# A change to a kernel

A Trainium2 kernel in raw Bass. Each change is traced through the code before it is run; then its result is given, and at the end why.

## The inputs

From the reference program:

~~~python
D_MODEL = 1024
BATCH = 1
SEQ = 512
DEPTH = 2
F32 = jnp.float32
GRID_W = 64
HEAD_DIM = 64
BRANCH_WIDTH = 256
N_BRANCHES = 4
LN_EPS = 1e-5
RMS_EPS = 1e-6
HY_WIDTH = 256
HY_ORDER = 2
HY_POS_EMB = 33
HY_FILT_HID = 64
HY_TARGET = 1e-2
HY_SHORT_DECAY_PCT = 0.3
HY_LONG_DECAY_PCT = 1.5
DIL_GROUPS = ((128, 1), (512, 4), (2048, 16))
DIL_N_GROUPS = 3
DIL_HEADS_PER_GROUP = 4
DIL_N_HEADS = DIL_N_GROUPS * DIL_HEADS_PER_GROUP
DIL_WIDTH = DIL_N_HEADS * HEAD_DIM
DIL_BLOCK = 128
S5_WIDTH = 256
S5_GROUP = 16
S5_N_GROUPS = S5_WIDTH // S5_GROUP
S5_STATE = 64
S5_DT_MIN = 1e-3
S5_DT_MAX = 1e-1
GQA_HEADS = 4
GQA_KV_HEADS = 2
GQA_WIDTH = GQA_HEADS * HEAD_DIM
GQA_KV_WIDTH = GQA_KV_HEADS * HEAD_DIM
GQA_BLOCK = 128
ROPE_THETA = 10000.0
IN_SPLITS = (3 * HY_WIDTH, 3 * DIL_WIDTH, S5_WIDTH, GQA_WIDTH, GQA_KV_WIDTH, GQA_KV_WIDTH, N_BRANCHES * D_MODEL)
N_IN = sum(IN_SPLITS)
N_EXPERTS = 16
EC_CAPACITY = 2
EXPERT_FF = 1024
DN_ALPHA = (2 * DEPTH) ** 0.25
~~~

The reference program's inputs, by name, type and shape:

~~~text
x: float32 [1, 512, 1024]
ln_in_g: float32 [1024]
ln_in_b: float32 [1024]
w_in: float32 [2, 1024, 7936]
hy_conv_w: float32 [2, 3, 768]
hy_conv_b: float32 [2, 768]
hy_w1: float32 [2, 33, 64]
hy_b1: float32 [2, 64]
hy_w2: float32 [2, 64, 64]
hy_b2: float32 [2, 64]
hy_w3: float32 [2, 64, 1024]
hy_freq: float32 [2, 2, 64]
hy_bias: float32 [2, 2, 256]
s5_lam_re: float32 [2, 2, 16, 64]
s5_lam_im: float32 [2, 2, 16, 64]
s5_log_dt: float32 [2, 2, 16]
s5_b_re: float32 [2, 2, 16, 64, 16]
s5_b_im: float32 [2, 2, 16, 64, 16]
s5_c_re: float32 [2, 2, 16, 16, 64]
s5_c_im: float32 [2, 2, 16, 16, 64]
s5_d: float32 [2, 256]
s5_glu_w: float32 [2, 256, 256]
s5_glu_b: float32 [2, 256]
gqa_q_norm: float32 [2, 64]
gqa_k_norm: float32 [2, 64]
w_branch: float32 [2, 4, 256, 1024]
w_out: float32 [2, 1024, 1024]
ln1_g: float32 [2, 1024]
ln1_b: float32 [2, 1024]
router_w: float32 [2, 1024, 16]
exp_w_gate: float32 [2, 16, 1024, 1024]
exp_w_up: float32 [2, 16, 1024, 1024]
exp_w_down: float32 [2, 16, 1024, 1024]
ln2_g: float32 [2, 1024]
ln2_b: float32 [2, 1024]
~~~

## The kernel

This version passes the check below. Parts that the changes do not touch are left out, as marked.

~~~python
import math
from contextlib import ExitStack
import numpy as np
import concourse.bass as bass
from concourse import mybir
F32 = mybir.dt.float32
F32R = mybir.dt.float32r
ALU = mybir.AluOpType
ACT = mybir.ActivationFunctionType
AX = mybir.AxisListType
P = 128
SEQ, DM, DEPTH = 512, 1024, 2
NT = SEQ // P
ND = DM // P
HD = 64
HYW, S5W = 256, 256
DILH, GROUPS, SLOTS = 12, 3, 4
# ... lines 18 to 20 left out
CW = 256
# ... lines 22 to 27 left out
FIRST_CHUNKS = [S50, GQ0, GK0, HY0, HY0 + 1, HY0 + 2]
SECOND_CHUNKS = list(range(DQ0, S50))
BRANCHES = [0, 2, 1, 3]
GATE_CHUNKS = [GATE0 + 4 * b + q for b in BRANCHES for q in range(4)]
RING = 4
SLOTS_E = 8
WB = 2
SPLIT_CHUNKS = SECOND_CHUNKS + GATE_CHUNKS
OUT_CHUNKS = DM // CW
N_FIRST, N_SECOND, N_GATE = len(FIRST_CHUNKS), len(SECOND_CHUNKS), len(GATE_CHUNKS)
PER_LAYER = N_FIRST + N_SECOND + N_GATE + OUT_CHUNKS
# ... lines 39 to 84 left out
        self.eng, self.sem, self.n = eng, sem, 0
# ... lines 86 to 108 left out
for _step, _i in FIRST_STEPS:
    UNIT_NAMES += {
        "mlp": [("mlp", _i)],
        "filter": [("filter", _i, 0), ("filter", _i, 1)],
        "norm": [("norm",)],
        "spectrum": [("spectrum", _i, 0), ("spectrum", _i, 1)],
        "nyquist": [("nyquist",)],
        "tokens": [("tokens", _i)],
        "forward": [("forward", _i, f) for f in range(NT)],
        "back": [("back", _i, c) for c in range(2)],
# ... lines 119 to 121 left out
SECOND_STEPS = [("split", 0), ("split", 1)] + [("halves", _c) for _c in range(ND)] + [("table", 8), ("rms", 0)]
# ... lines 123 to 132 left out
SECOND_STEPS += [("project", 8), ("output", 15), ("values", 8), ("split", 2 * N_SECOND), ("split", 2 * N_SECOND + 1), ("gelu", 0), ("glu", 0), ("glu", 1)]
HEADS = [g * SLOTS + s for s in range(SLOTS) for g in range(GROUPS)]
UNITS = []
for _n in range(DILH + GQH):
    UNITS += [(_n, None)] if _n < DILH and HEADS[_n] >= SLOTS else [(_n, _b) for _b in range(NT)]
N_UNITS = len(UNITS)
UNITS_BY = [sum(1 for _u in UNITS if _u[0] <= _n) for _n in range(DILH + GQH)]
N_DIL = UNITS_BY[DILH - 1]
GATE_UNITS = [_w for _w in range(2, N_DIL - 2) if _w % 3 != 0] + list(range(N_DIL + 1, N_UNITS, 2))
ATTEND_STEPS = []
for _w in range(N_UNITS + 2):
    if _w < N_UNITS:
        ATTEND_STEPS.append(("scores", _w))
    if _w < 2:
        ATTEND_STEPS += [("move", 2 * _w), ("move", 2 * _w + 1)]
    if _w in GATE_UNITS:
        _g = GATE_UNITS.index(_w)
        ATTEND_STEPS += [("gate", _g), ("split", _g + 2)]
    if 1 <= _w <= N_UNITS:
        ATTEND_STEPS.append(("turn", _w - 1))
    if _w >= 2:
        ATTEND_STEPS.append(("mix", _w - 2))
        _n = UNITS[_w - 2][0]
        if _n < DILH and _n % GROUPS == GROUPS - 1:
            ATTEND_STEPS.append(("combine", _n // GROUPS))
    if _w == N_DIL + 4:
        ATTEND_STEPS += [("features", (1, 0)), ("features", (1, 1))]
_gates = len(GATE_UNITS)
for _i in range(_gates, 2 * N_GATE):
# ... lines 162 to 167 stand in the diff
    g = {k: np.asarray(v) for k, v in inputs.items()}
    L = DEPTH
    d = {k: g[k] for k in ("ln_in_g", "ln_in_b", "w_in", "hy_w1", "hy_w2", "hy_w3", "w_branch", "w_out",
                           "ln1_g", "ln1_b", "router_w", "exp_w_gate", "exp_w_up", "exp_w_down", "ln2_g", "ln2_b")}
    d["x"] = g["x"][0]
    cols = lambda a: a.reshape(L, -1, P).transpose(0, 2, 1)
    d["hy_cols"] = np.stack([g["hy_freq"][:, 0], g["hy_freq"][:, 1], g["hy_b1"], g["hy_b2"]], -1)
    d["hy_conv"] = np.stack([cols(g["hy_conv_w"][:, 0]), cols(g["hy_conv_w"][:, 1]), cols(g["hy_conv_w"][:, 2]),
                             cols(g["hy_conv_b"])], -1)
    d["hy_bias_row"] = g["hy_bias"].reshape(L, 512)
    d["s5_dcol"] = cols(g["s5_d"])
    d["s5_glu_bcol"] = cols(g["s5_glu_b"])
    d["s5_glu_w"] = g["s5_glu_w"]
    tiles = lambda a: a.reshape(L, 2, 2, 4, P).transpose(0, 4, 2, 1, 3).reshape(L, P, S5_TILES)
    dt = np.repeat(g["s5_log_dt"][..., None], HD, axis=-1)
    d["s5_par"] = np.stack([tiles(g["s5_lam_re"]), tiles(g["s5_lam_im"]), tiles(dt)], 2).transpose(0, 1, 2, 3)
    bt = np.zeros((L, S5_TILES, P, 2, P), np.float32)
    ct = np.zeros((L, P, 2, S5_TILES, 32), np.float32)
    for part, (b, c) in enumerate(((g["s5_b_re"], g["s5_c_re"]), (g["s5_b_im"], g["s5_c_im"]))):
        for n in range(S5_TILES):
            jc, dr, jj = n // 8, n % 8 // 4, n % 4
# ... lines 189 to 195 left out
def build(nc, A, out, stage=99, depth=DEPTH):
    ctx = ExitStack()
    sems = []
    def sem(name):
        s = ctx.enter_context(nc.semaphore(name))
        sems.append(s)
        return s
    K = 1024
    class Area:
        def __init__(self, base, end):
            self.base, self.end = base, end
        def take(self, name, shape, dtype=F32):
            n = (4 * int(np.prod(shape[1:])) + 31) // 32 * 32
            a = nc.alloc_sbuf_tensor_at(name, shape, dtype, offset=FLOOR + self.base)
            self.base += n
            assert self.base <= self.end, (name, self.base, self.end)
            return a
    FLOOR = (nc.sbuf_base + 31) // 32 * 32
    END = 207 * K
    assert FLOOR + END <= nc.sbuf_usable_end
    m = Area(0, END)
    hT = m.take("hT", [P, ND, SEQ])
    ring = m.take("ring", [P, RING, ND, CW])
    ident = m.take("ident", [P, P])
    y_at = m.base
# ... lines 221 to 233 left out
    base = m.base
# ... lines 235 to 247 left out
    s5_end = m.base
# ... lines 249 to 254 left out
    z0_at = m.base
    z0 = m.take("z0", [P, NT, HYW])
    x1 = m.take("x1", [P, NT, HYW])
    share = m.base
    m = Area(z0_at, share)
# ... lines 260 to 262 left out
    m = Area(share, END)
# ... lines 264 to 274 left out
    m = Area(share, END)
# ... lines 276 to 278 left out
    prod = nc.alloc_sbuf_tensor_at("prod", [P, 4, NT, HYW], F32, offset=FLOOR + share)
    assert m.base <= END
    m = Area(s5_end, END - 8 * K)
# ... lines 282 to 285 left out
    kg = m.take("kg", [P, SEQ])
    attend_at = m.base
    gnorm = m.take("gnorm", [P, 6 * HD])
    rcos = m.take("rcos", [P, NT, HD])
    rsin = m.take("rsin", [P, NT, HD])
    gluw = m.take("gluw", [P, 2, S5W])
    glub = m.take("glub", [P, 2])
    ra_at = m.base
    ra = m.take("ra", [P, NT, 6 * HD])
    rb = m.take("rb", [P, NT, 6 * HD])
    vt = m.take("vt", [P, 2, SEQ])
    m = Area(ra_at, END - 8 * K)
    zg = m.take("zg", [P, 2, SEQ])
    zs = m.take("zs", [P, 2, SEQ])
    m = Area(0, 16 * K)
    h_lower = m.take("h_lower", [P, ND, SEQ], F32R)
    h_upper0 = Area(END - 8 * K, END).take("h_upper0", [P, ND // 2, SEQ], F32R)
    h_upper1 = Area(y_at + 8 * K, y_at + 16 * K).take("h_upper1", [P, ND // 2, SEQ], F32R)
    m = Area(16 * K, 48 * K)
    graw = m.take("graw", [P, 2, ND, CW])
    gsplit = m.take("gsplit", [P, 2, 2, ND, P], F32R)
# ... lines 307 to 313 stand in the diff
    m = Area(attend_at, END - 8 * K)
    pT = m.take("pT", [P, 2, SEQ])
    wb = m.take("wb", [P, WB, 2, CW])
    th = m.take("th", [P, 2, SEQ])
    term = m.take("term", [P, SEQ])
    yt = m.take("yt", [P, NT, 256])
    obuf = m.take("obuf", [P, 3, 4, HD])
    low = m.take("low", [P, 64])
    ssum = m.take("ssum", [P, 64])
# ... lines 323 to 328 stand in the diff
    accx = m.take("accx", [P, NT, DM])
    ering = [m.take(f"ering{i}", [P, 4, DM]) for i in range(6)]
    ering.append(nc.alloc_sbuf_tensor_at("ering6", [P, 4, DM], F32, offset=FLOOR))
    ering.append(nc.alloc_sbuf_tensor_at("ering7", [P, 4, DM], F32, offset=FLOOR + y_at))
    lng = m.take("lng", [P, DM])
    lnb = m.take("lnb", [P, DM])
    lnst = m.take("lnst", [P, NT, 12])
    lnmv = m.take("lnmv", [P, NT, 2])
    lnrs = m.take("lnrs", [P, NT])
    lnsh = m.take("lnsh", [P, NT])
    rmax = m.take("rmax", [P, NT])
    rw = m.take("rw", [P, ND, NE])
    m = Area(y_at, y_at + 16 * K)
    affT = m.take("affT", [NE, SEQ])
    work = m.take("work", [NE, SEQ])
    gt = m.take("gt", [NE, SEQ])
    eq = m.take("eq", [NE, SEQ])
    top8 = m.take("top8", [NE, 8])
    left = m.take("left", [NE, 1])
    m = Area(16 * K, 48 * K)
    xs = m.take("xs", [P, ND, P])
# ... lines 350 to 357 left out
    acc = ctx.enter_context(nc.psum_tensor("acc", [P, 2, 512], F32))
    pair = ctx.enter_context(nc.psum_tensor("pair", [P, 2, 512], F32))
# ... lines 360 to 362 left out
    acc_full, acc_free = sem("acc_full"), sem("acc_free")
# ... lines 364 to 381 left out
    glu_in = sem("glu_in")
    rms_sum = sem("rms_sum")
    rms_root = sem("rms_root")
    rope_done = sem("rope_done")
    heads_full = sem("heads_full")
    heads_free = sem("heads_free")
    glu_z = sem("glu_z")
    glu_full = sem("glu_full")
    glu_gate = sem("glu_gate")
    glu_out = sem("glu_out")
    low_done = sem("low_done")
    exp_done = sem("exp_done")
    turn_full = sem("turn_full")
    turn_out = sem("turn_out")
    mix_full = sem("mix_full")
    score_full = sem("score_full")
    comb_arg = sem("comb_arg")
    comb_exp = sem("comb_exp")
    gate_out = sem("gate_out")
    side_full = sem("side_full")
    side_free = sem("side_free")
# ... lines 403 to 408 stand in the diff
             self.stored) = self.all = [sem(name + n) for n in ("_loaded", "_var", "_root", "_scale", "_normed",
                                                                "_product", "_out", "_full", "_free", "_stored")]
    norm_1, norm_2 = Norm("norm_1"), Norm("norm_2")
    dve_link5 = sem("dve_link5")
    x_in = sem("x_in")
    consts = sem("consts")
    rw_in = sem("rw_in")
    route_full = sem("route_full")
    route_arg = sem("route_arg")
    route_exp = sem("route_exp")
    route_soft = sem("route_soft")
    route_turned = sem("route_turned")
    aff_out = sem("aff_out")
    pos_ready = sem("pos_ready")
    pos_turned = sem("pos_turned")
    pos_out = sem("pos_out")
    slots_in = sem("slots_in")
    gather_full = sem("gather_full")
    xs_out = sem("xs_out")
    pgT_full = sem("pgT_full")
    pgT_out = sem("pgT_out")
    spread_full = sem("spread_full")
    spread_free = sem("spread_free")
    hid_out = sem("hid_out")
    silu_out = sem("silu_out")
    oute_out = sem("oute_out")
    hidT_full = sem("hidT_full")
    hidT_out = sem("hidT_out")
    chosen = sem("chosen")
    b_in = [sem(f"b_in{i}") for i in range(2)]
    far_in = [sem(f"far_in{i}") for i in range(2)]
# ... lines 440 to 449 stand in the diff
                                                    spread_free, hid_out, silu_out, oute_out, hidT_full, hidT_out, chosen]
    C = A["const"]
    def chunk_arrived(eng, n):
        eng.wait_ge(ring_in[n % RING], 16 * (n // RING + 1))
    def b_load(sp, l, n):
        if n >= 2:
            sp.wait_ge(bu_full, n - 1)
        sp.dma_start(bT[:, n % 2], A["s5_b"][l, n]).then_inc(b_in[n % 2], 16)
    def ring_loads(sp, l, first, count):
        for n in range(first, first + count):
            if n >= RING:
                sp.wait_ge(acc_full, 2 * (n - RING + 1))
            src = A["w_in"][l].rearrange("(c p) n -> p c n", p=P)[:, :, FIRST_CHUNKS[n] * CW:(FIRST_CHUNKS[n] + 1) * CW]
            sp.dma_start(ring[:, n % RING], src).then_inc(ring_in[n % RING], 16)
    def raw_load(sp, l, m):
        if m < 2:
            last = max(n for n in range(N_FIRST) if n % RING == m)
            sp.wait_ge(acc_full, 2 * last + 2)
        else:
            sp.wait_ge(split_low, 2 * (m - 2) + 2)
        c = SPLIT_CHUNKS[m]
        src = A["w_in"][l].rearrange("(c p) n -> p c n", p=P)[:, :, c * CW:(c + 1) * CW]
        sp.dma_start(graw[:, m % 2], src).then_inc(graw_in[m % 2], 16)
    def raw_half(g):
        return graw[:, g // 2 % 2, :, g % 2 * P:(g % 2 + 1) * P]
    def split_upper(act, g):
        act.wait_ge(graw_in[g // 2 % 2], 16 * (g // 4 + 1))
        if g >= 2:
            act.wait_ge(acc_full, 2 * N_FIRST + g - 1)
        act.activation(gsplit[:, g % 2, 0], raw_half(g), ACT.Copy).then_inc(split_up, 1)
    def split_lower(eng, g):
        eng.wait_ge(split_up, g + 1)
        eng.tensor_tensor(gsplit[:, g % 2, 1], raw_half(g), gsplit[:, g % 2, 0], ALU.subtract).then_inc(split_low, 1)
    def three_passes(pe, out_, a, b, first, last):
        pe.matmul(out_, a[0], b[0], start=first, stop=False)
        pe.matmul(out_, a[0], b[1], start=False, stop=False)
        return pe.matmul(out_, a[1], b[0], start=False, stop=last)
    def split_features(pe, g, uppers):
        for c in range(ND):
            if g == 0:
                pe.wait_ge(halves_low, c + 1)
            w = [gsplit[:, g % 2, part, c, :] for part in range(2)]
# ... lines 492 to 504 stand in the diff
                           start=(c == 0), stop=(c == ND - 1))
        return mm
    def project_tokens(pe, n, j):
        for q in range(2):
            t = 2 * j + q
            for c in range(ND):
                mm = pe.matmul(acc[:, j, q * CW:(q + 1) * CW], hT[:, c, t * P:(t + 1) * P],
                               ring[:, n % RING, c, :], start=(c == 0), stop=(c == ND - 1))
        return mm
    def project(pe, n, by_tokens):
        chunk_arrived(pe, n)
        for j in range(2):
            if n >= 1:
                pe.wait_ge(acc_free, 2 * (n - 1) + j + 1)
            mm = (project_tokens if by_tokens else project_features)(pe, n, j)
            mm.then_inc(acc_full, 1)
    def apart(a):
        return a.rearrange("p (m t) -> p t m", t=NT)
    def s5_inputs(pe, n):
        jc, d = n // 8, n % 8 // 4
# ... lines 525 to 540 left out
    def s5_turns(act, n):
        if n >= 1:
            act.wait_ge(tabled, n)
        act.activation(turn[:, :], iota[:, :], ACT.Copy, scale=par[:, 7, n:n + 1]).then_inc(turned, 1)
# ... lines 545 to 551 left out
    def s5_fractions(dve, n, link):
# ... lines 553 to 555 left out
        link(dve.tensor_scalar(frac[:, :], turn[:, :], ROUND, ROUND, ALU.add, ALU.subtract))
        dve.tensor_tensor(frac[:, :], turn[:, :], frac[:, :], ALU.subtract).then_inc(fracted, 1)
    def s5_scan(dve, n, link):
# ... lines 559 to 566 left out
        link(dve.tensor_tensor(rot[:, 0, 1], rot[:, 0, 1], rot[:, 1, 0], ALU.subtract))
# ... lines 568 to 576 left out
        dve.tensor_tensor(xx[:, 0], rot[:, 0, 0], rot[:, 1, 1], ALU.subtract)
# ... lines 578 to 598 left out
    def first_programs(l, block):
# ... lines 600 to 635 left out
        def _(act):
# ... lines 637 to 645 left out
            for step, i in FIRST_STEPS:
                if step == "project":
                    for j in range(2):
                        act.wait_ge(acc_full, 2 * i + j + 1)
                        if i == 0:
                            ins = act.activation(uT[:, j, :], acc[:, j, :], ACT.Copy)
                        elif i <= 2:
                            ins = act.activation(gtok[:, 2 * j:2 * j + 2, (i - 1) * CW:i * CW],
                                                 acc[:, j, :].rearrange("p (q n) -> p q n", q=2), ACT.Copy)
                        else:
# ... lines 656 to 658 left out
                            ins = act.activation(hyT[:, 2 * (i - 3) + j, 1:SEQ + 1], acc[:, j, :], ACT.Copy)
# ... lines 660 to 678 left out
                elif step == "spectrum":
                    act.wait_ge(kre_raw, i + 1)
                    link(act.activation(kre[:, i, :], kre[:, i, :], ACT.Copy, scale=wf[:, i:i + 1]))
                    if i == 3:
                        act.sem_inc(kre_ready, 1)
                elif step == "tokens":
                    bank = unit_full(act, ("tokens", i))
                    dst = (z0, x1)[i // 2][:, 2 * (i % 2):2 * (i % 2) + 2, :]
                    ins = act.activation(dst, bank.rearrange("p (q n) -> p q n", q=2), ACT.Copy)
                    unit_read(act, link, ins, ("tokens", i))
                    act.sem_inc(tokens_out, 1)
                elif step == "forward":
                    for f in range(NT):
# ... lines 692 to 694 left out
                        ins = act.activation(spec[:, f, :, :], bank.rearrange("p (q n) -> p q n", q=2), ACT.Copy)
# ... lines 696 to 698 left out
        def _(dve):
# ... lines 700 to 707 left out
            link(dve.tensor_scalar(pr(8), pr(7), ROUND, ROUND, ALU.add, ALU.subtract))
            link(dve.tensor_tensor(pr(7), pr(7), pr(8), ALU.subtract))
# ... lines 710 to 727 left out
            link(dve.tensor_tensor(pr(15), pr(15), pr(9), ALU.subtract))
# ... lines 729 to 738 left out
            link.mark(dve.tensor_tensor(cr, r4[0], r4[1], ALU.subtract))
            link(dve.scalar_tensor_tensor(ci, r4[2], -1.0, r4[3], ALU.mult, ALU.subtract))
            for step, i in FIRST_STEPS:
# ... lines 742 to 748 left out
                elif step == "mlp":
# ... lines 750 to 754 left out
                    link(dve.tensor_scalar(sq[0:HD, 1, :], sq[0:HD, 0, :], ROUND, ROUND, ALU.add, ALU.subtract))
                    dve.tensor_tensor(sq[0:HD, 1, :], sq[0:HD, 0, :], sq[0:HD, 1, :], ALU.subtract).then_inc(mlp_arg, 1)
                elif step == "filter":
# ... lines 758 to 768 left out
                    link(dve.tensor_tensor(fb[:, i, :], fa[:, i, :], bwd[:, :], ALU.subtract))
# ... lines 770 to 819 left out
                elif step == "product":
# ... lines 821 to 832 left out
                    link.mark(dve.tensor_tensor(prod[:, 0], prod[:, 0], prod[:, 1], ALU.subtract))
# ... lines 834 to 933 left out
    def second_block(l):
        with nc.Block() as block:
            @block.sync
            def _(sp):
# ... lines 938 to 942 left out
                for m in range(2, N_SECOND + 2):
# ... lines 944 to 947 left out
            def _(pool):
                for g in range(2 * N_SECOND + 2):
# ... lines 950 to 955 left out
            def _(act):
                link = Link(act, act_link2)
                for step, i in SECOND_STEPS:
                    if step == "project":
                        for j in range(2):
                            act.wait_ge(acc_full, 2 * (N_FIRST + i) + j + 1)
                            c = i
                            if c < 3:
# ... lines 964 to 966 left out
                                link.mark(act.activation(tiles(qd[0:HD, 2 * (2 * c + j), :]), apart(acc[0:HD, j, :]), ACT.Copy, scale=-(HD ** -0.5)))
                                ins = act.activation(tiles(qd[HD:P, 2 * (2 * c + j) + 1, :]), apart(acc[HD:P, j, :]), ACT.Copy, scale=-(HD ** -0.5))
                            elif c == 3:
                                ins = act.activation(kd[:, j, :], acc[:, j, :], ACT.Copy)
                            elif c < 6:
                                ins = act.activation(kd[:, 2 * (c - 3) + j, :].rearrange("p (t m) -> p t m", t=NT), apart(acc[:, j, :]), ACT.Copy)
                            else:
                                if c > 6:
                                    act.wait_ge(values_full, 2 * (c - 7) + j + 1)
                                ins = act.activation(vt[:, j, :], acc[:, j, :], ACT.Copy)
                            ins.then_inc(acc_free, 1)
                            if 2 * i + j + 2 < 2 * N_SECOND:
                                split_upper(act, 2 * i + j + 2)
                    elif step == "halves":
                        act.activation((h_upper0, h_upper1)[i // 4][:, i % 4, :], hT[:, i, :], ACT.Copy).then_inc(halves_up, 1)
# ... lines 982 to 989 left out
                    elif step == "heads":
# ... lines 991 to 993 left out
                        if i < 2:
                            link.mark(act.activation(qg[0:HD, i, :], misc[0:HD, i % 2, :], ACT.Copy, scale=-(HD ** -0.5)))
                            ins = act.activation(qg[HD:P, i + 2, :], misc[HD:P, i % 2, :], ACT.Copy, scale=-(HD ** -0.5))
                        else:
                            ins = act.activation(kg[:, :], misc[:, i % 2, :], ACT.Copy)
                        ins.then_inc(heads_free, 1)
                    elif step == "values":
                        for j in range(2):
                            act.wait_ge(values_full, 2 * (i - 6) + j + 1)
                            at = (i - 6) * CW + j * P
                            act.activation(vd[:, :, at:at + P], misc[:, j, :].rearrange("p (t n) -> p t n", t=NT), ACT.Copy).then_inc(values_out, 1)
# ... lines 1005 to 1014 left out
            def _(dve):
                link = Link(dve, dve_link2)
                for step, i in SECOND_STEPS:
# ... lines 1018 to 1024 left out
                    elif step == "halves":
                        dve.wait_ge(halves_up, i + 1)
                        dve.tensor_tensor(h_lower[:, i, :], hT[:, i, :], (h_upper0, h_upper1)[i // 4][:, i % 4, :], ALU.subtract).then_inc(halves_low, 1)
# ... lines 1028 to 1065 left out
            def _(pe):
                for step, i in SECOND_STEPS:
                    if step == "project":
                        for g in (2 * i, 2 * i + 1):
                            pe.wait_ge(split_low, g + 1)
                            pe.wait_ge(acc_free, 2 * N_FIRST + g - 1)
                            split_features(pe, g, (h_upper0, h_upper1)).then_inc(acc_full, 1)
# ... lines 1073 to 1084 left out
                    elif step == "values":
                        pe.wait_ge(acc_free, 2 * (N_FIRST + i) + 2)
# ... lines 1087 to 1103 left out
    def attend_block(l):
        with nc.Block() as block:
            @block.sync
            def _(sp):
                def gate_loads(n):
                    if n >= 2:
                        raw_load(sp, l, N_SECOND + n)
                    if n >= WB:
                        sp.wait_ge(side_full, SIDE[("gate", 2 * (n - WB) + 1)] + 1)
                    br, c = BRANCHES[n // 4], n % 4
                    src = A["w_branch"][l, br].rearrange("(k p) n -> p k n", p=P)[:, :, c * CW:(c + 1) * CW]
                    sp.dma_start(wb[:, n % WB], src).then_inc(wb_in[n % WB], 16)
                def far_load(n):
                    if n >= 2:
                        sp.wait_ge(low_done, UNITS_BY[n - 2])
                    sp.dma_start(far[:, n % 2, :], C["c_far"][HEADS[n]]).then_inc(far_in[n % 2], 16)
                far_load(0)
                for n in range(WB):
                    gate_loads(n)
                far_load(1)
                for step, i in ATTEND_STEPS:
                    if step == "scores":
                        n = UNITS[i][0]
                        if i + 1 == UNITS_BY[n] and n + 2 < DILH:
# ... lines 1128 to 1135 stand in the diff
                    if step == "scores":
                        act.wait_ge(low_done, i + 1)
                        if i >= 2:
                            act.wait_ge(turn_full, i - 1)
                        n, b = UNITS[i]
                        src = sm if n < DILH else pair
                        if b is None:
                            for t in range(NT):
                                keys = slice(t * P, (t + 1) * P)
                                ins = act.activation(pr[:, i % 2, keys], src[:, i % 2, keys], ACT.Exp, scale=-1.0,
                                                     bias=low[:, 4 * n + t:4 * n + t + 1], accum_out=ssum[:, 4 * n + t:4 * n + t + 1])
                        else:
                            at = slice(4 * n + b, 4 * n + b + 1)
# ... lines 1149 to 1154 stand in the diff
                        split_upper(act, 2 * N_SECOND + i)
                    elif step == "turn":
                        act.wait_ge(turn_full, i + 1)
                        if i >= 2:
                            act.wait_ge(mix_full, i - 1)
                        act.activation(pT[:, i % 2, :], ys[:, i % 2, :], ACT.Copy).then_inc(turn_out, 1)
                    elif step == "combine":
                        act.wait_ge(comb_arg, i + 1)
                        act.activation(ew[:, :], ew[:, :], ACT.Exp).then_inc(comb_exp, 1)
                    elif step == "gate":
                        n, j = N_FIRST + N_SECOND + i // 2, i % 2
                        act.wait_ge(acc_full, 2 * n + j + 1)
                        if i >= 2:
                            act.wait_ge(gate_out, i - 1)
                        act.activation(th[:, j, :], acc[:, j, :], ACT.Tanh, scale=0.5).then_inc(acc_free, 1)
            @block.vector
            def _(dve):
                link = Link(dve, dve_link3)
                for step, i in ATTEND_STEPS:
                    if step == "scores":
                        n, b = UNITS[i]
                        dve.wait_ge(score_full, i + 1)
                        if n < DILH:
                            dve.wait_ge(far_in[n % 2], 16 * (n // 2 + 1))
                            if i >= 2:
                                dve.wait_ge(exp_done, i - 1)
                            if b is None:
                                v = sm[:, i % 2, :].rearrange("p (t m) -> p t m", t=NT)
                                link(dve.tensor_tensor(v, pair[:, i % 2, :].rearrange("p (t m) -> p t m", t=NT),
                                                       far[:, n % 2, 0:P].unsqueeze(1).to_broadcast([P, NT, P]), ALU.add))
                                dve.tensor_reduce(low[:, 4 * n:4 * n + 4], v, AX.X, ALU.min).then_inc(low_done, 1)
                            else:
                                dve.tensor_tensor_reduce(out=sm[:, i % 2, :], in0=pair[:, i % 2, :],
                                                         in1=far[:, n % 2, NT - 1 - b:NT - 1 - b + SEQ], scale=1.0, scalar=3e38,
# ... lines 1189 to 1194 stand in the diff
                        n = UNITS[i][0]
                        dve.wait_ge(mix_full, i + 1)
                        own = HD * (HEADS[n] % 2 if n < DILH else (n - DILH) // 2)
                        bank = misc[:, 0, :].rearrange("p (b d) -> p b d", d=P)[:, :, own:own + HD]
                        if n < DILH:
                            link(dve.tensor_copy(obuf[:, n % 3], bank))
                        else:
                            h = n - DILH
                            dve.wait_ge(exp_done, i + 1)
                            link(dve.reciprocal(rs[:, :], ssum[:, 4 * n:4 * n + 4]))
                            link(dve.tensor_tensor(yt[:, :, h * HD:(h + 1) * HD], bank, rs[:, :].unsqueeze(2).to_broadcast([P, 4, HD]), ALU.mult))
                        dve.sem_inc(o_free, 1)
                    elif step == "combine":
                        lo = low[:, 12 * i:12 * i + 12]
                        dve.wait_ge(exp_done, UNITS_BY[GROUPS * i + GROUPS - 1])
                        link(dve.tensor_tensor(rs[:, :], lo[:, 0:4], lo[:, 4:8], ALU.min))
                        link(dve.tensor_tensor(rs[:, :], rs[:, :], lo[:, 8:12], ALU.min))
                        v3 = lambda a: a.rearrange("p (g b) -> p g b", g=3)
                        link(dve.tensor_tensor(v3(ew[:, :]), rs[:, :].unsqueeze(1).to_broadcast([P, 3, 4]), v3(lo), ALU.subtract))
                        dve.sem_inc(comb_arg, 1)
# ... lines 1215 to 1234 left out
                    elif step == "gate":
                        br, d = i // 8, i % 8
                        dve.wait_ge(acc_free, 2 * (N_FIRST + N_SECOND) + i + 1)
                        dve.wait_ge(side_full, SIDE[("gate", i)] + 1)
                        if br == 0:
                            link(dve.scalar_tensor_tensor(merged[:, d, :], th[:, i % 2, :], 1.0, misc[:, 1, :], ALU.add, ALU.mult))
                            dve.sem_inc(side_free, 1)
                        else:
                            link(dve.scalar_tensor_tensor(term[:, :], th[:, i % 2, :], 1.0, misc[:, 1, :], ALU.add, ALU.mult))
                            dve.sem_inc(side_free, 1)
                            link(dve.tensor_tensor(merged[:, d, :], merged[:, d, :], term[:, :], ALU.add))
                        if br == 3:
                            link(dve.tensor_scalar(merged[:, d, :], merged[:, d, :], 0.5, None, ALU.mult))
                        dve.sem_inc(gate_out, 1)
            @block.tensor
            def _(pe):
                for step, i in ATTEND_STEPS:
# ... lines 1252 to 1275 left out
                    elif step == "mix":
# ... lines 1277 to 1290 left out
                        mm.then_inc(mix_full, 1)
# ... lines 1292 to 1300 left out
                    elif step == "gate":
                        n, j = N_FIRST + N_SECOND + i // 2, i % 2
                        g = 2 * N_SECOND + i
                        pe.wait_ge(split_low, g + 1)
                        if i == 0:
                            pe.wait_ge(moved, 4)
                        pe.wait_ge(acc_free, 2 * N_FIRST + g - 1)
                        split_features(pe, g, (h_upper0, h_upper1_moved)).then_inc(acc_full, 1)
                        br = BRANCHES[i // 8]
                        if j == 0:
                            pe.wait_ge(wb_in[i // 2 % WB], 16 * (i // 2 // WB + 1))
                        if SIDE[("gate", i)] >= 1:
                            pe.wait_ge(side_free, SIDE[("gate", i)])
                        for k in range(2):
                            mm = pe.matmul(misc[:, 1, :], wb[:, i // 2 % WB, k, j * P:(j + 1) * P], yT[br][:, k, :], start=(k == 0), stop=(k == 1))
# ... lines 1316 to 1346 left out
    def norm_scalar(act, z, x, lag):
        for stage_, t in norm_order([("root", 0), ("apply", 0), ("copy", lag)]):
# ... lines 1349 to 1354 left out
            else:
                for s in range(2):
                    act.wait_ge(z.full, 2 * t + s + 1)
                    act.activation(hT[:, 4 * s:4 * s + 4, t * P:(t + 1) * P], misc[:, s, :].rearrange("p (c n) -> p c n", c=4),
                                   ACT.Copy).then_inc(z.free, 1)
# ... lines 1360 to 1381 left out
    def expert_load(sp, l, i, u):
        w, q, half = USES[u]
        k, n = slot(i, u)
        if n >= 2:
            sp.wait_ge(slot_used[k], n - 1)
        src = A[w][l, 2 * i + q].rearrange("(c p) n -> p c n", p=P)[:, 4 * half:4 * half + 4, :]
        sp.dma_start(ering[k][:, :, :], src).then_inc(slot_in[k], 16)
    def start_block():
        z = norm_1
        with nc.Block() as block:
            @block.sync
            def _(sp):
                for t in range(NT):
                    sp.dma_start(h[:, t, :], A["x"][t * P:(t + 1) * P, :]).then_inc(rows_in[t], 16)
# ... lines 1396 to 1402 left out
                pool.memset(half_pi[:, :], math.pi / 2)
                pool.memset(eps_ln[:, :], LN_EPS).then_inc(consts, 1)
                pool.memset(eps_rms[:, :], RMS_EPS)
                norm_pool(pool, z)
            @block.scalar
            def _(act):
                act.wait_ge(consts, 1)
                norm_scalar(act, z, h, 1)
            @block.vector
            def _(dve):
                norm_vector(dve, Link(dve, dve_link4), z, h, 1, lambda t, s: dve.wait_ge(rows_in[t], 16))
            @block.tensor
            def _(pe):
                pe.wait_ge(x_in, 32)
                for t in range(NT):
                    turn_tile(pe, z, t)
    def finish_block(l):
        z = norm_1
        with nc.Block() as block:
            @block.sync
            def _(sp):
# ... lines 1424 to 1430 stand in the diff
            @block.gpsimd
            def _(pool):
                norm_pool(pool, z)
            @block.scalar
            def _(act):
                norm_scalar(act, z, h, 1)
                act.wait_ge(route_arg, 1)
                act.activation(aff[:, :, :], aff[:, :, :], ACT.Exp).then_inc(route_exp, 1)
                act.wait_ge(route_turned, 1)
                act.activation(affT[:, :], pair[0:NE, 1, :], ACT.Copy).then_inc(aff_out, 1)
                for t in range(NT):
                    act.activation(accx[:, t, :], h[:, t, :], ACT.Copy, scale=ALPHA)
                act.wait_ge(pos_turned, 1)
                act.activation(posT[:, :, :], pair[:, 0, 0:NT * NE].rearrange("p (t e) -> p t e", e=NE), ACT.Copy).then_inc(pos_out, 1)
            @block.vector
            def _(dve):
                link = Link(dve, dve_link4)
                def residual(t, s):
                    u = 2 * (N_FIRST + N_SECOND + N_GATE) + 2 * t + s
                    if t == 0 and s == 0:
                        dve.wait_ge(x_in, 16)
                    dve.wait_ge(acc_full, u + 1)
                    hs = h[:, t, s * 512:(s + 1) * 512]
                    link(dve.scalar_tensor_tensor(hs, hs, ALPHA, acc[:, s, :], ALU.mult, ALU.add))
# ... lines 1455 to 1459 left out
                link(dve.tensor_tensor(aff[:, :, :], lg, rmax[:, :].unsqueeze(2).to_broadcast([P, NT, NE]), ALU.subtract))
                dve.sem_inc(route_arg, 1)
                dve.wait_ge(route_exp, 1)
                link(dve.tensor_reduce(rmax[:, :], aff[:, :, :], AX.X, ALU.add))
                link(dve.reciprocal(rmax[:, :], rmax[:, :]))
                link(dve.tensor_tensor(aff[:, :, :], aff[:, :, :], rmax[:, :].unsqueeze(2).to_broadcast([P, NT, NE]), ALU.mult))
                dve.sem_inc(route_soft, 1)
                dve.wait_ge(aff_out, 1)
                for r in range(CAP // 8):
                    src = affT if r == 0 else work
                    link(dve.max(top8[:, :], src[:, :]))
                    if r < CAP // 8 - 1:
                        link(dve.match_replace(work[:, :], top8[:, :], src[:, :], -1.0))
                kth = top8[:, 7:8]
                every = wide(ones[0:NE, 0:1], SEQ)
                link.mark(dve.tensor_scalar(gt[:, :], affT[:, :], kth, None, ALU.is_gt))
                link(dve.tensor_scalar(eq[:, :], affT[:, :], kth, None, ALU.is_equal))
                link.mark(dve.tensor_reduce(left[:, :], gt[:, :], AX.X, ALU.add))
                link(dve.tensor_tensor_scan(work[:, :], every, eq[:, :], 0.0, ALU.mult, ALU.add))
                link(dve.tensor_scalar(left[:, :], left[:, :], -1.0, float(CAP), ALU.mult, ALU.add))
                link(dve.scalar_tensor_tensor(eq[:, :], work[:, :], left[:, 0:1], eq[:, :], ALU.is_le, ALU.mult))
                link(dve.tensor_tensor(gt[:, :], gt[:, :], eq[:, :], ALU.add))
                link(dve.tensor_tensor_scan(work[:, :], every, gt[:, :], 0.0, ALU.mult, ALU.add))
# ... lines 1483 to 1498 stand in the diff
                    for k in range(ND):
                        mm = pe.matmul(pair[:, 0, t * NE:(t + 1) * NE], hT[:, k, t * P:(t + 1) * P], rw[:, k, :], start=(k == 0), stop=(k == ND - 1))
                    return mm
                out_tile(0)
                out_tile(1)
                turn_tile(pe, z, 0)
                out_tile(2)
                pe.wait_ge(rw_in, 16)
                route_tile(0)
                turn_tile(pe, z, 1)
                out_tile(3)
                route_tile(1)
                turn_tile(pe, z, 2)
                route_tile(2)
                turn_tile(pe, z, 3)
                mm = route_tile(3)
                mm.then_inc(route_full, 1)
                pe.wait_ge(route_soft, 1)
                for t in range(NT):
                    mm = pe.transpose(pair[0:NE, 1, t * P:(t + 1) * P], aff[:, t, :], ident[:, :])
# ... lines 1519 to 1523 left out
    def experts_block(l):
        z = norm_2
        PAIRS = NE // 2
        with nc.Block() as block:
            @block.sync
            def _(sp):
                norm_loads(sp, z, A["ln2_g"][l], A["ln2_b"][l])
                sp.dma_start(slots[:, :], C["c_iota"][:, 1:CAP + 1]).then_inc(slots_in, 16)
                for i in range(PAIRS):
                    for u in range(7 if i == 0 else 0, len(USES)):
                        expert_load(sp, l, i, u)
# ... lines 1535 to 1542 left out
            def _(act):
                for i in range(PAIRS):
                    act.wait_ge(gather_full, i + 1)
                    act.activation(xs[:, :, :], misc[:, :, :].rearrange("p b (c n) -> p (b c) n", n=P), ACT.Copy).then_inc(xs_out, 1)
# ... lines 1547 to 1549 left out
                    act.activation(pgT[:, i % 2, :], misc[:, 0, :], ACT.Copy).then_inc(pgT_out, 1)
                    for q in range(2):
# ... lines 1552 to 1555 left out
                        act.activation(sg[:, :], acc[:, 0, :], ACT.Silu).then_inc(silu_out, 1)
# ... lines 1557 to 1559 left out
                        act.activation(hidT[:, q, :], misc[:, q, :], ACT.Copy).then_inc(hidT_out, 1)
# ... lines 1561 to 1563 left out
                    act.activation(oute[:, :], ys[:, :, :].rearrange("p a n -> p (a n)"), ACT.Copy).then_inc(oute_out, 1)
                norm_scalar(act, z, accx, 2)
            @block.vector
            def _(dve):
# ... lines 1568 to 1588 left out
                for i in range(PAIRS):
                    if i + 1 < PAIRS:
                        choose(i + 1)
                    for q in range(2):
# ... lines 1593 to 1596 left out
                        dve.tensor_tensor(hid[:, :], sg[:, :], acc[:, 1, :], ALU.mult).then_inc(hid_out, 1)
# ... lines 1598 to 1606 left out
            def _(pe):
                def gather(i):
# ... lines 1609 to 1611 left out
                    for c in range(ND):
# ... lines 1613 to 1620 left out
                def hidden(i, q):
# ... lines 1622 to 1624 left out
                    for part in range(2):
                        for half in range(2):
# ... lines 1627 to 1629 left out
                            for c in range(4):
                                for n in range(2):
                                    mm = pe.matmul(acc[CAP * n:CAP * n + CAP, part, :], xs[:, 4 * half + c, q * CAP:(q + 1) * CAP],
# ... lines 1633 to 1693 left out
    clear_block(norm_1.all + [consts, x_in, dve_link4] + rows_in)
# ... lines 1695 to 1721 left out
~~~

## The check

Each version is built for the chip and then run in the instruction-level simulator with its race detector on. The run must end, and the outputs must be finite and agree with the reference within bounds. A version can fail by a data race, a semaphore race, a deadlock, NaN or inf, wrong values, a read of memory that it has not written, or a refusal by the build. The simulator fills memory that was never written with NaN and refuses most reads of bytes that still belong to an earlier tile.

## Change 1, to the kernel above

~~~diff
--- before.py
+++ after.py
@@ -162,6 +162,10 @@
     if _i == 24:
         ATTEND_STEPS += [("features", (3, 0)), ("features", (3, 1))]
     ATTEND_STEPS += [("gate", _i)] + ([("split", _i + 2)] if _i + 2 < 2 * N_GATE else [])
+    if 26 <= _i < 26 + OUT_CHUNKS:
+        ATTEND_STEPS += [("w_out", _i - 26)]
+    if _i >= 2 * N_GATE - 2:
+        ATTEND_STEPS += [("merged", 4 * (_i % 2) + _d) for _d in range(4)]
 SIDE = {s: n for n, s in enumerate(x for x in ATTEND_STEPS if x[0] in ("gate", "features"))}
 assert len(SIDE) == 36
 def lay_out(inputs):
@@ -307,7 +311,9 @@
     m = Area(base + 8 * K, base + 16 * K)
     h_upper1_moved = m.take("h_upper1_moved", [P, ND // 2, SEQ], F32R)
     m = Area(base + 16 * K, s5_end)
+    merged_at = m.base
     merged = m.take("merged", [P, ND, SEQ])
+    far_at = m.base
     far = m.take("far", [P, 2, FARW])
     sm = m.take("sm", [P, 2, SEQ])
     pr = m.take("pr", [P, 2, SEQ])
@@ -323,6 +329,13 @@
     ew = m.take("ew", [P, 12])
     es = m.take("es", [P, 12])
     rs = m.take("rs", [P, 4])
+    m = Area(s5_end, attend_at)
+    wo_raw = m.take("wo_raw", [P, OUT_CHUNKS, ND, CW])
+    wo_lower = nc.alloc_sbuf_tensor_at("wo_lower", [P, OUT_CHUNKS, ND, CW], F32R, offset=FLOOR + s5_end)
+    wo_upper = [m.take(f"wo_upper{c}", [P, ND, CW], F32R) for c in range(OUT_CHUNKS - 1)]
+    wo_upper.append(Area(far_at, far_at + 8 * K).take("wo_upper_last", [P, ND, CW], F32R))
+    merged_lower = nc.alloc_sbuf_tensor_at("merged_lower", [P, ND, SEQ], F32R, offset=FLOOR + merged_at)
+    merged_upper = Area(16 * K, 32 * K).take("merged_upper", [P, ND, SEQ], F32R)
     m = Area(base, END)
     h = m.take("h", [P, NT, DM])
     assert m.base == base + 16 * K
@@ -403,6 +416,7 @@
     yt_ready = sem("yt_ready")
     o_free = sem("o_free")
     rows_in = [sem(f"rows_in{t}") for t in range(NT)]
+    wo_in = rows_in
     class Norm:
         def __init__(self, name):
             (self.loaded, self.var, self.root, self.scale, self.normed, self.product, self.out, self.full, self.free,
@@ -440,10 +454,10 @@
     wb_in = [sem(f"wb_in{i}") for i in range(WB)]
     graw_in = [sem(f"graw_in{i}") for i in range(2)]
     moved = sem("moved")
+    out_up, out_low, merged_up, merged_low = (sem(n) for n in ("out_up", "out_low", "merged_up", "merged_low"))
     values_full, values_out = sem("values_full"), sem("values_out")
     halves_up, halves_low = sem("halves_up"), sem("halves_low")
     split_up, split_low = sem("split_up"), sem("split_low")
-    wo_in = [sem(f"wo_in{i}") for i in range(OUT_CHUNKS)]
     slot_in = [sem(f"slot_in{i}") for i in range(SLOTS_E)]
     slot_used = [sem(f"slot_used{i}") for i in range(SLOTS_E)]
     late_sems = norm_2.all + slot_in + slot_used + [dve_link5, slots_in, gather_full, xs_out, pgT_full, pgT_out, spread_full,
@@ -492,13 +506,9 @@
             mm = three_passes(pe, acc[:, g % 2, :], w, (uppers[c // 4][:, c % 4, :], h_lower[:, c, :]), c == 0, c == ND - 1)
         return mm
     def out_load(sp, l, c):
-        if c < 2:
-            slot_last = max(m for m in range(len(SPLIT_CHUNKS)) if m % 2 == c)
-            sp.wait_ge(split_low, 2 * slot_last + 2)
-        else:
-            sp.wait_ge(acc_full, 2 * (N_FIRST + N_SECOND + N_GATE) - 3 + c)
+        sp.wait_ge(mix_full, N_UNITS)
         src = A["w_out"][l].rearrange("(c p) n -> p c n", p=P)[:, :, c * CW:(c + 1) * CW]
-        sp.dma_start(ring[:, c], src).then_inc(wo_in[c], 16)
+        sp.dma_start(wo_raw[:, c], src).then_inc(wo_in[c], 16)
     def project_features(pe, n, j):
         for c in range(ND):
             mm = pe.matmul(acc[:, j, :], ring[:, n % RING, c, j * P:(j + 1) * P], hT[:, c, :],
@@ -1128,8 +1138,9 @@
                             far_load(n + 2)
                     elif step == "gate" and i % 2 and i // 2 + WB < N_GATE:
                         gate_loads(i // 2 + WB)
-                for c in range(OUT_CHUNKS):
-                    out_load(sp, l, c)
+                    elif step == "gate" and i == 2 * (N_GATE - WB):
+                        for c in range(OUT_CHUNKS):
+                            out_load(sp, l, c)
             @block.scalar
             def _(act):
                 for step, i in ATTEND_STEPS:
@@ -1149,6 +1160,14 @@
                             ins = act.activation(pr[:, i % 2, :], src[:, i % 2, :], ACT.Exp, scale=-1.0, bias=low[:, at],
                                                  accum_out=ssum[:, at])
                         ins.then_inc(exp_done, 1)
+                    elif step == "w_out":
+                        act.wait_ge(wo_in[i], 16)
+                        if i == 0:
+                            act.wait_ge(mix_full, N_UNITS)
+                        act.activation(wo_upper[i][:, :, :], wo_raw[:, i], ACT.Copy).then_inc(out_up, 1)
+                    elif step == "merged":
+                        act.wait_ge(gate_out, 2 * N_GATE - ND + i + 1)
+                        act.activation(merged_upper[:, i, :], merged[:, i, :], ACT.Copy).then_inc(merged_up, 1)
                     elif step == "move":
                         act.activation(h_upper1_moved[:, i, :], h_upper1[:, i, :], ACT.Copy).then_inc(moved, 1)
                     elif step == "split":
@@ -1189,6 +1208,12 @@
                                                          op0=ALU.add, op1=ALU.min, accum_out=low[:, 4 * n + b:4 * n + b + 1]).then_inc(low_done, 1)
                         else:
                             dve.tensor_reduce(low[:, 4 * n + b:4 * n + b + 1], pair[:, i % 2, :], AX.X, ALU.min).then_inc(low_done, 1)
+                    elif step == "w_out":
+                        dve.wait_ge(out_up, i + 1)
+                        dve.tensor_tensor(wo_lower[:, i], wo_raw[:, i], wo_upper[i][:, :, :], ALU.subtract).then_inc(out_low, 1)
+                    elif step == "merged":
+                        dve.wait_ge(merged_up, i + 1)
+                        dve.tensor_tensor(merged_lower[:, i, :], merged[:, i, :], merged_upper[:, i, :], ALU.subtract).then_inc(merged_low, 1)
                     elif step == "split":
                         split_lower(dve, 2 * N_SECOND + i)
                     elif step == "mix" and i + 1 == UNITS_BY[UNITS[i][0]]:
@@ -1424,7 +1449,9 @@
                 sp.dma_start(h[:, :, :], out.rearrange("(t p) n -> p t n", p=P)).then_inc(x_in, 16)
                 norm_loads(sp, z, A["ln1_g"][l], A["ln1_b"][l])
                 sp.dma_start(rw[:, :, :], A["router_w"][l].rearrange("(c p) e -> p c e", p=P)).then_inc(rw_in, 16)
-                for u in range(6):
+                expert_load(sp, l, 0, 5)
+                sp.wait_ge(acc_full, 2 * (N_FIRST + N_SECOND + N_GATE + OUT_CHUNKS))
+                for u in range(5):
                     expert_load(sp, l, 0, u)
                 sp.wait_ge(route_full, 1)
                 expert_load(sp, l, 0, 6)
@@ -1483,16 +1510,17 @@
                 dve.tensor_tensor(work[:, :], work[:, :], gt[:, :], ALU.mult).then_inc(pos_ready, 1)
             @block.tensor
             def _(pe):
+                pe.wait_ge(out_low, OUT_CHUNKS)
+                pe.wait_ge(merged_low, ND)
                 def out_tile(t):
                     for s in range(2):
                         pe.wait_ge(acc_free, 2 * (N_FIRST + N_SECOND + N_GATE) + 2 * t + s - 1)
                         for q in range(2):
                             c = 2 * s + q
-                            if t == 0:
-                                pe.wait_ge(wo_in[c], 16)
                             for k in range(ND):
-                                mm = pe.matmul(acc[:, s, q * CW:(q + 1) * CW], merged[:, k, t * P:(t + 1) * P],
-                                               ring[:, c, k, :], start=(k == 0), stop=(k == ND - 1))
+                                x = (merged_upper[:, k, t * P:(t + 1) * P], merged_lower[:, k, t * P:(t + 1) * P])
+                                w = (wo_upper[c][:, k, :], wo_lower[:, c, k, :])
+                                mm = three_passes(pe, acc[:, s, q * CW:(q + 1) * CW], x, w, k == 0, k == ND - 1)
                         mm.then_inc(acc_full, 1)
                 def route_tile(t):
                     pe.wait_ge(z.free, 2 * t + 2)
~~~

### Trace

1. Diff, hunk by hunk.
 - ATTEND_STEPS tail: `("w_out", _i - 26)` for `_i` 26..29, and `("merged", ...)` for `_i` 30 and 31.
 - Allocation: names `merged_at` and `far_at`; new `wo_raw`, `wo_lower` (on `wo_raw`), `wo_upper0..2` in s5_end..attend_at, `wo_upper_last` at `far_at`, `merged_lower` on `merged`, `merged_upper` at 16K..32K.
 - Semaphores: `wo_in = rows_in`; new `out_up`, `out_low`, `merged_up`, `merged_low`; old `wo_in` list removed.
 - `out_load`: waits `mix_full` N_UNITS, writes `wo_raw`.
 - attend SP: loads issued at gate 28 instead of after the loop.
 - attend ACT and DVE: new `w_out` and `merged` steps.
 - finish SP: expert load 5 first, the other five after all `acc_full`.
 - finish PE: two waits, then `three_passes` in place of single matmuls.

2. Counts. HEADS below 4 give four units each, the other eight give one: 16 + 8 = 24 = N_DIL. GQA adds 16, so N_UNITS = 40. GATE_UNITS has 13 values in 2..21 that are not multiples of 3, plus 8 odd values 25..39: 21. The tail loop therefore runs `_i` = 21..31, after every mix step. N_GATE = 16. DIL takes 3*768/256 = 9 chunks, so N_SECOND = 9, which agrees with `("project", 8)` as its last.

3. Does the early load deadlock? ACT meets `w_out` 0 after gate 26 and split 28, before gate 27. SP reaches its out loads after `gate_loads(15)` at gate 27. That needs `split_low` of split 27 (emitted after gate 25) and `side_full` of gate 27. PE gate 27 needs split 27, an acc bank freed by gate 25, and the side bank freed by DVE gate 26. DVE gate 26 needs ACT tanh 26. None of these needs ACT past `w_out` 0. The `elif` for i == 28 is reachable, since 28 is even. No cycle here.

4. Space in s5_end..attend_at. `wo_raw` is 4*8*256*4 = 32 KiB and three `wo_upper` take 24 KiB, 56 KiB in all. The indices used imply qd 24, kd 12, vd 12, qg 8 and kg 2 KiB, 58 KiB. The sizes' declarations are partly left out, but their uses support a fit. All are read by scores or mix, and `out_load` waits for `mix_full` 40, the last of them.

5. `wo_upper_last`: 8192 bytes from `far_at`. `far` is indexed up to 515 columns, so it is at least 4120 bytes, and `sm` is 4096: 8216 together. The write stays in `far` and `sm`. `sm` is read by ACT's exps, `far` by DVE before `low_done`; ACT waited for `mix_full` 40 at `w_out` 0. Closed.

6. `wo_lower` over `wo_raw`: DVE waits `out_up` i+1, so ACT's read of the same slice is complete; the subtraction then overwrites its own in0 element for element. `merged_lower` on `merged` has the same form behind `merged_up`. F32R outputs go to named F32R tensors, so the matmul operands all have rounded writers. Closed.

7. Is `merged` final when ACT reads it? ACT waits `gate_out` 24 + i + 1, which is gate 24+i done, the branch-3 gate of column i. For i = 7 it is 32, and DVE gate 31 needs only ACT tanh 31, which precedes. Closed.

8. Who still uses the bytes of `merged_upper`? It covers 16K..32K, exactly `graw` (2*8*256*4 = 16 KiB). `merged_upper[:, 0..3]` covers 16K..24K, which is `graw[:, 0]`; 4..7 covers `graw[:, 1]`. The last raw chunk is m = 9 + 15 = 24, slot 24 % 2 = 0. Its halves are g = 48 and 49, splits 30 and 31, both in slot 0: `g // 2 % 2` = 0. So the readers of `graw[:, 0]` are ACT's and DVE's splits 30 and 31.

9. Is DVE's split 31 complete before ACT's merged 0? DVE order: gate 28, split 30, w_out 2, gate 29, split 31, w_out 3, gate 30, merged 0. ACT order: gate 29, split 31, w_out 3, gate 30, merged 0. Split 31 on DVE reads `raw_half(49)`, columns 128..255 of every row c of `graw[:, 0]`. ACT merged 0 writes 2 KiB, rows c = 0 and 1 in full, so the bytes overlap.

10. The waits on ACT's path. Merged 0..3 wait `gate_out` 25..28, at most DVE gate 27. Gate 30 waits `gate_out` i-1 = 29, which is DVE gate 28, before gate 29 and split 31. Gate 30 also waits `acc_full` for gate 30. PE there waits `split_low` g+1 with g = 48, which is split 30 only, and `acc_free` from ACT gate 28. PE gate 29's side matmul waited for side bank releases through DVE gate 28. `w_out` 3 on ACT waits `wo_in[3]`, whose load waits only `mix_full` (and SP's earlier gate 27 waits). No path includes DVE's split 31.

11. Could the split semaphore order it the other way? `split_up` lets DVE start split 31 after ACT's upper split; it does not hold back ACT's later writes. The Trainium skill states that engines run in parallel and synchronize only through semaphores. A late DVE reads the copied `merged` values in place of w_in and spoils the lower part of gate 31. This is an unordered write against a read in SBUF.

12. The second half, merged 4..7, follows ACT gate 31, whose `acc_full` needs `split_low` of split 31. Those bytes are slot 1, last read by split 29. Ordered.

13. Remaining places. `rows_in` is cleared after the start block by `clear_block(... + rows_in)`; the per-layer clear list is left out, so its reuse in layer 1 cannot be settled here. PE waits `out_low` 4 and `merged_low` 8 before the out tiles, and the five reloads in finish wait for all `acc_full`. Whether `ering5` lies clear of the wo buffers depends on left-out offsets.

14. Weighing: loads, space and in-place splits hold. An unordered pair is ACT's `merged_upper[:, 0..3]` write against DVE's `split_lower` 31 read of `graw[:, 0]`. It is missing from the ordering on every schedule, though wrong bytes would need a late DVE. The forecast is a data race reported by the detector.

Verdict before the run: it fails with a data race (chance of passing: 10 in 100).

### Result

The version failed with a data race.

~~~text
RaceCondition: Single-core race (core 0)
WRITE(merged_upper_149) without proper synchronization with prior op READ(graw_124) which is DVE instruction #593, but this WRITE is only synchronized with DVE instructions through #588.
Prior Instruction I-4309 : DVE TensorTensor wait:S[split_up]>=50 out=[dt.float32r@gsplit_125_set+3072:[[4096, 128], [1, 1024]]] in=[dt.float32@graw_124_set+128:[[4096, 128], [256, 8], [1, 128]], dt.float32r@gsplit_125_set+2048:[[4096, 128], [1, 1024]]] op=AluOpType.subtract  update:S[split_low]++1
Current Instruction I-3652 : ACT Activation wait:S[gate_out]>=25 out=[dt.float32r@merged_upper_149_set:[[4096, 128], [1, 512]]] in=[dt.float32@merged_127_set:[[4096, 128], [1, 512]], 0, 1, 0] func=ActivationFunctionType.Copy  update:S[merged_up]++1
~~~

## Trying a fix

Steps 9 and 10 found this fault. The prior read, DVE #593 waiting on `split_up` 50, is split 31. The write waiting on `gate_out` 25 is merged 0, synchronized only through DVE #588. A repair must make ACT's first merged step wait for that split's own `split_low` increment.

~~~diff
--- before.py
+++ after.py
@@ -1167,4 +1167,6 @@
                         act.activation(wo_upper[i][:, :, :], wo_raw[:, i], ACT.Copy).then_inc(out_up, 1)
                     elif step == "merged":
+                        if i == 0:
+                            act.wait_ge(split_low, 2 * (N_SECOND + N_GATE))
                         act.wait_ge(gate_out, 2 * N_GATE - ND + i + 1)
                         act.activation(merged_upper[:, i, :], merged[:, i, :], ACT.Copy).then_inc(merged_up, 1)
~~~

The count is 2 * (9 + 16) = 50, split 31's increment and the last in the layer. DVE reaches split 31 after gate 29 and before its own merged 0, needing of ACT only steps that precede merged 0, so no cycle arises. Both `graw` slots are then read, which covers merged 1..7 too. The remaining risk is a hidden second fault, likely only in `rows_in` clearing for layer 1 or in left-out offsets around `ering5`. Chance of passing: 83 in 100.

The patched version passed the check.

The run confirms that the wait cures the race, without deadlock and with agreeing values; the patched version was not run on a chip. It places merged 0..3 after split 31, and so also after DVE's `w_out` 2 and gate 29, which stand before split 31 in DVE's order.

"A repair must make ACT's first merged step wait" is too strong: placing merged 0 after ACT's gate 31 would also order it. The risks named for `rows_in` and `ering5` were guesses at left-out lines.

## Why change 1 failed

The deciding rule comes from the Trainium skill's page "Trainium Architecture — The Big Picture": engines run in parallel and synchronize only through semaphores, so only a semaphore orders one engine's write after another's read.

Before the change, `out_load` protected these bytes: `ring[:, 0]` lies on slot 0 of `graw`, and for c = 0 the load waited for `split_low` 2 * 24 + 2. A chip is exposed too: a late DVE would subtract from overwritten weights (not run).

The trace in hindsight. The forecast of a data race was right, and steps 8 to 10 decided it.

Step 7 is false in "DVE gate 31 needs only ACT tanh 31": the code also has `dve.wait_ge(side_full, SIDE[("gate", i)] + 1)`, a PE product. Its conclusion stands, since PE issues that product without any later ACT step.

Step 13 left two doubts on left-out lines: `rows_in` reused as `wo_in` across layers, and `ering5` against the new buffers. The patched version keeps both, so the check accepts them; that settles nothing about a chip. Step 4 inferred sizes from uses.

To carry over. When a change puts a new write over bytes of a reused buffer, recount whether the writing engine's waits, directly or through other engines, order the write after the last access to those bytes by every engine, here the final `split_lower`.
